# A change to a kernel

A Trainium2 kernel in raw Bass. Each change is traced through the code before it is run; then its result is given, and at the end why.

## The inputs

From the reference program:

~~~python
D_MODEL = 1024
BATCH = 1
SEQ = 512
DEPTH = 2
N_EVEN = (DEPTH + 1) // 2
N_ODD = DEPTH // 2
EPS = 1e-6
GDN_HEADS = D_MODEL // 256
GDN_DK = 128
GDN_DV = 128
GDN_CONV = 4
GDN_CHUNK = 64
SB_HEADS = D_MODEL // 128
SB_DH = 64
SB_BLOCK = 128
RET_HEADS = D_MODEL // 256
RET_DK = 256
RET_DV = 512
RET_CHUNK = 128
ROPE_BASE = 10000.0
FFN_HIDDEN = ((8 * D_MODEL // 3 + 255) // 256) * 256
GDN_QK = GDN_HEADS * GDN_DK
GDN_VW = GDN_HEADS * GDN_DV
SB_W = SB_HEADS * SB_DH
HYB_SPLITS = (GDN_QK, GDN_QK, GDN_VW, GDN_VW, GDN_HEADS, GDN_HEADS, SB_W, SB_W, SB_W)
HYB_IN = sum(HYB_SPLITS)
CONV_CH = 2 * GDN_QK + GDN_VW
MIX_W = GDN_VW + SB_W
RET_QK = RET_HEADS * RET_DK
RET_VW = RET_HEADS * RET_DV
RET_SPLITS = (RET_QK, RET_QK, RET_VW, RET_VW)
RET_IN = sum(RET_SPLITS)
HEAD_DIM = 64
MOBA_HEADS = 8
MOBA_BLOCK = 256
MOBA_TOPK = 3
MOBA_QCHUNK = 16
DIFF_HEADS = 4
DIFF_HEAD_DIM = 64
DIL_HEADS = 8
DIL_CONFIGS = ((128, 1), (512, 4), (2048, 16))
DIL_BLOCK = 128
def setup_inputs(seed=0):
    out = dict(first_inputs(seed))
    for name, value in second_inputs(seed + 1).items():
        if name != "x":
            out[name + "_2"] = value
    return out
def setup_inputs(seed=0):
    import zlib
    import numpy as np
    out = dict(_drawn_inputs(seed))
    spreads = {}
    factors = {'sb_q_norm': 5.977,
     'sb_k_norm': 6.518,
     'even_norm1_2': 3.061,
     'diff_subln_2': 4.568,
     'odd_norm1_2': 8.0,
     'mla_q_norm_2': 8.0,
     'mla_kv_norm_2': 8.0,
     'ffn_norm_2': 2.99,
     'ffn_conv_b_2': 4.285}
    for name, (base, spread) in spreads.items():
        noise = np.random.default_rng([zlib.crc32(name.encode()), seed]).standard_normal(out[name].shape)
        drawn = base * np.exp(spread * noise) if base else spread * noise
        out[name] = __import__('jax').numpy.asarray(drawn.astype(out[name].dtype))
    for name, factor in factors.items():
        out[name] = (out[name] * factor).astype(out[name].dtype)
    return out
~~~

## The kernel

This version passes the check below. Parts that the changes do not touch are left out, as marked.

~~~python
from contextlib import ExitStack
import numpy as np
import concourse.bass as bass
from concourse import mybir
F32 = mybir.dt.float32
F32R = mybir.dt.float32r
ALU = mybir.AluOpType
ACT = mybir.ActivationFunctionType
P = 128
T = 512
NEG = -1.0e30
ADD, SUB, MUL, MAX, MIN = ALU.add, ALU.subtract, ALU.mult, ALU.max, ALU.min
# ... lines 13 to 49 left out
class Line:
# ... lines 51 to 53 left out
    def up(self, signal, *event, by=1):
        sem = SHARED.get(signal, signal)
        self.n[sem] = self.n.get(sem, 0) + by
        if self.sems is None:
            assert self.events.setdefault(signal, (self.who, {}))[0] == self.who, signal
            assert event not in self.events[signal][1], (signal, event)
            self.events[signal][1][event] = self.n[sem]
            return None, by
        return self.sems[sem], by
# ... lines 63 to 65 left out
    def dma(self, signal, *event):
        return self.up(signal, *event, by=16)
    def wait_ge(self, signal, *event):
        if self.sems is None:
            return
        sem, count = SHARED.get(signal, signal), self.events[signal][1][event]
        if self.passed.get(sem, 0) < count:
            self.passed[sem] = count
            self.e.wait_ge(self.sems[sem], count)
class Memory:
    def __init__(self, nc, ctx, dram):
        self.nc, self.dram = nc, dram
# ... lines 78 to 85 left out
        with nc.sbuf_tensor("Rf", [P, 16 * T], F32) as self.Rf:
# ... lines 87 to 94 left out
        self.mod = sb("mod", 96)
        self.acol = sb("acol", 16)
        self.csil = sb("csil", 8)
# ... lines 98 to 100 left out
        self.ada = [sb(f"ada{i}", 256)[:, :] for i in range(2)]
        self.FN = 11040
        self.F = sb("F", self.FN)
        self.ps = [ctx.enter_context(nc.psum_tensor(f"ps{i}", [P, T], F32)) for i in range(8)]
        self.plan = slab_order()
        self.at = {(name, j): n for n, (name, j, _) in enumerate(self.plan)}
# ... lines 107 to 109 left out
    def k(self, name):
        i = CONST.index(name)
        return self.cst[:, i * P:(i + 1) * P]
# ... lines 113 to 122 left out
    def f(self, at, n=T):
# ... lines 124 to 131 left out
def sp_slab(e, s, m, n):
# ... lines 133 to 140 left out
    e.dma_start(m.raw[i][:, 0:size], m.dram[name][j]).then_inc(*s.dma(f"raw{i}", n))
# ... lines 142 to 158 left out
def mm(e, out, l, r, start=True, stop=True):
    return e.matmul(out, l, r, start=start, stop=stop, skip_group_check=True)
# ... lines 161 to 168 left out
def pe_tiles(e, s, m, n, banks, src, ready):
    s.wait_ge("wlo", n)
    hi, lo = m.w(n)
    kc = hi.shape[1]
    for k in range(kc):
        ready(k)
        for c, b in enumerate(banks):
            t = mm3(e, m.ps[b][:, :], hi[:, k, c * P:(c + 1) * P], lo[:, k, c * P:(c + 1) * P], *src(k), k == 0, k == kc - 1)
            if k == kc - 1:
                t.then_inc(*s.up("tile", n, c))
        if k < kc - 1:
            yield
    s.also("tile", n, "all")
# ... lines 182 to 191 left out
def act_x(e, s, m, st, n):
# ... lines 193 to 203 left out
    if st in NEXT:
        e.activation(m.h(n)[0], x, ACT.Copy, scale=m.col(NEXT[st], n)).then_inc(*s.up("h_hi", st, n))
def pool_x(e, s, m, st, n):
    if 0 < n < 6:
# ... lines 208 to 210 left out
        e.tensor_tensor(m.sacc[:, :], m.sacc[:, :], m.tmp[(n + 1) % 2], ADD).then_inc(*s.up("sacc", st, n))
# ... lines 212 to 217 left out
def pe_squares(e, s, m, st, bank):
    s.wait_ge("sacc", st, 5)
    mm(e, m.ps[bank][:, :], m.k("ones"), m.sacc[:, :], True, False)
    s.wait_ge("sq", st, 6)
    mm(e, m.ps[bank][:, :], m.k("ones"), m.tmp[1], False, False)
    s.wait_ge("sq", st, 7)
    mm(e, m.ps[bank][:, :], m.k("ones"), m.tmp[0], False, True).then_inc(*s.up("squares", st))
def pe_squares_by_token(e, s, m, st, bank):
    for c in range(4):
        for n, part in enumerate((m.sacc[:, :], m.tmp[1], m.tmp[0])):
            t = mm(e, m.ps[bank][:, c:c + 1], part[:, c * P:(c + 1) * P], m.k("ones")[:, 0:1], n == 0, n == 2)
    t.then_inc(*s.up("squares_tok", st))
def act_rsqrt(e, s, m, out, ps, scale, signal, *event):
    e.activation(out, ps, table(e, s, ACT.Ln), scale=scale, bias=m.eps[:, 0:1]).then_inc(*s.up(signal + "_ln", *event))
    s.wait_ge(signal + "_ln", *event)
    e.activation(out, out, table(e, s, ACT.Exp), scale=-0.5).then_inc(*s.up(signal, *event))
def act_rs(e, s, m, st, bank):
    s.wait_ge("squares", st)
    act_rsqrt(e, s, m, m.rs[:, :], m.ps[bank][:, :], 1.0 / 1024, "rs", st)
def act_rs_by_token(e, s, m, st, bank):
    s.wait_ge("squares_tok", st)
    act_rsqrt(e, s, m, m.acol[:, 12:16], m.ps[bank][:, 0:4], 1.0 / 1024, "rcol", st)
def dve_norm(e, s, m, st, gain):
    at, a = MOD[gain], m.acol[:, 0:8]
    slot = lambda n: m.f(m.FN - T * (n % 4 + 1))
    s.wait_ge("mod", *MOD_ALL[gain])
    e.tensor_scalar(a, m.mod[:, at + 8:at + 16], 1.0, None, ADD).then_inc(*s.up("acol", gain, 0))
# ... lines 245 to 248 left out
    for n in range(9):
# ... lines 250 to 257 left out
        if n and (n - 1) % 2 == 0:
            hi, lo = m.h(n - 1)
            s.wait_ge("h_hi", gain, n - 1)
            e.scalar_tensor_tensor(out=lo, in0=slot(n - 1), scalar=m.mod[:, at + n - 1:at + n], in1=hi.bitcast(F32), op0=ADD, op1=SUB).then_inc(*s.up("h_lo", gain, n - 1))
def act_norm(e, s, m, st, gain):
    at = MOD[gain]
    s.wait_ge("mod", *MOD_ALL[gain])
    for n in range(8):
        a, hi, b = m.f(m.FN - T * (n % 4 + 1)), m.h(n)[0], m.mod[:, at + n:at + n + 1]
# ... lines 267 to 276 left out
def h_ready(s, gain):
    def ready(k):
        s.wait_ge("h_lo_pool" if gain in MOD and k % 2 else "h_lo", gain, k)
    return ready
def dve_ada(e, s, m, w, acc, key):
    w = w.rearrange("p (k n) -> p k n", k=8)
    a = m.ada[acc][:, 0:w.shape[2]]
    for k in range(8):
        if k:
            s.wait_ge("ada_k", *key, k - 1)
            e.scalar_tensor_tensor(out=a, in0=w[:, k, :], scalar=m.csil[:, k:k + 1], in1=a, op0=MUL, op1=ADD).then_inc(*s.up("ada_k", *key, k))
        else:
            s.wait_ge("csil")
# ... lines 290 to 297 stand in the diff
def dve_ada_bias(e, s, m, col, n, bank, signal, key):
    s.wait_ge(signal, *key)
    e.tensor_tensor(m.mod[:, col:col + n], m.ps[bank][:, 0:n], m.col("adab", col, n), ADD).then_inc(*s.up("mod", *key))
FIRST = (0, 4, 1, 5, 2, 6, 3, 7)
ROW = 8192
def first_slab(m, j):
    if j < 4:
        a = m.f(2048 * j, 2048)
    else:
        a = m.E[:, 0:2048] if j == 4 else m.Rf[:, 2048 * (j - 5):2048 * (j - 4)]
    return a
def first_row(m, i):
    return m.f(ROW + 256 * (i % 2), 256)[0:1, :]
def sp_start(e, s, m):
    for n in range(4, 8):
        e.dma_start(m.xc(n), m.dram["x"][n]).then_inc(*s.dma(f"x_in{n}", n))
    for j in FIRST:
        if j == 3:
            sp_slab(e, s, m, 0)
        e.dma_start(first_slab(m, j), m.dram["ada0"][j]).then_inc(*s.dma(f"first{j}"))
    sp_slab(e, s, m, 1)
def act_start(e, s, m):
    e.dma_start(m.cols[:, :], m.dram["cols"]).then_inc(*s.dma("cols"))
    for n in range(4):
        e.dma_start(m.xc(n), m.dram["x"][n]).then_inc(*s.dma(f"x_in{n}", n))
    s.wait_ge("cols")
    s.wait_ge("eps")
    e.activation(m.csil[:, :], m.col("c", 0, 8), table(e, s, ACT.Silu)).then_inc(*s.up("csil"))
    for n in range(8):
        act_x(e, s, m, None, n)
    act_row(e, s, m, 0)
    act_rs(e, s, m, None, 0)
    act_row(e, s, m, 1)
# ... lines 331 to 338 stand in the diff
    s.wait_ge("mod_mm", i)
    if i >= 2:
        s.wait_ge("mod_turn", i - 2)
    e.activation(first_row(m, i), m.ps[1 + i % 2][0:1, 0:256], ACT.Copy).then_inc(*s.up("mod_row", i))
def act_start_norm(e, s, m, i):
    for n in (2 * i, 2 * i + 1):
        a, hi, b = m.f(m.FN - T * (n % 4 + 1)), m.h(n)[0], m.mod[:, n:n + 1]
        s.wait_ge("normed", "nm0", n)
        e.activation(hi, a, ACT.Identity, bias=b).then_inc(*s.up("h_hi", "nm0", n))
        if n % 2:
            s.wait_ge("h_hi", "nm0", n)
# ... lines 350 to 356 stand in the diff
            dve_slab(e, s, m, 0)
        elif what == "scale":
            s.wait_ge(f"first{4 + i}")
            if i >= 2:
                s.wait_ge("ada_sum", "first", i - 2)
            run(dve_ada(e, s, m, first_slab(m, 4 + i), i % 2, ("first", i)))
        else:
            dve_start_norm(e, s, m, i)
def dve_start_norm(e, s, m, i):
    slot = lambda n: m.f(m.FN - T * (n % 4 + 1))
    at, a = 2 * i, m.acol[:, 2 * i:2 * i + 2]
    dve_ada_bias(e, s, m, 8 + at, 2, 3 + i % 2, "ada_sum", ("first", i))
    s.wait_ge("mod_turn", i)
    e.tensor_tensor(m.mod[:, at:at + 2], m.ps[5 + i % 2][:, 0:2], m.col("adab", at, 2), ADD).then_inc(*s.up("mod", "shift", i))
    s.wait_ge("mod", "first", i)
    e.scalar_tensor_tensor(out=a, in0=m.mod[:, 8 + at:10 + at], scalar=1.0, in1=m.col("nm0", at, 2), op0=ADD, op1=MUL).then_inc(*s.up("acol", "nm0", i))
    s.wait_ge("acol", "nm0", i)
    s.wait_ge("mod", "shift", i)
# ... lines 375 to 384 left out
    e.scalar_tensor_tensor(out=lo, in0=slot(at), scalar=m.mod[:, at:at + 1], in1=hi.bitcast(F32), op0=ADD, op1=SUB).then_inc(*s.up("h_lo", "nm0", at))
def pool_start(e, s, m):
    e.dma_start(m.cst[:, :], m.dram["const"]).then_inc(*s.dma("const"))
    e.memset(m.eps[:, 0:1], 1.0e-6)
    e.memset(m.eps[:, 1:2], 1.0).then_inc(*s.up("eps"))
    for n in range(8):
        pool_x(e, s, m, None, n)
    pool_norm(e, s, m, "nm0")
def pe_start(e, s, m):
# ... lines 394 to 400 stand in the diff
            pe_squares(e, s, m, None, 0)
        elif what == "shift":
            s.wait_ge(f"first{i}")
            if i >= 2:
                s.wait_ge("mod_row", i - 2)
            w = first_slab(m, i).rearrange("p (k n) -> p k n", k=8)
            for k in range(8):
# ... lines 408 to 423 stand in the diff
MOD_GATE = {"hyb": ("h", 23), "s0": ("f", 3), "ret": ("f", 27), "s1": ("f", 27)}
MOD_ALL = {"nm0": ("first", 7), "nf0": ("h", 39), "nm1": ("f", 27), "nf1": ("f", 27)}
def dve_residual(e, s, m, st, slab, c, n, bank, gate, event):
    s.wait_ge("tile", slab, c)
    if gate is not None:
        s.wait_ge("mod", *MOD_GATE[st])
    x, ps = m.xc(n), m.ps[bank][:, :]
    if gate is None:
        e.tensor_tensor(x, ps, x, ADD).then_inc(*s.up("x", *event))
    else:
        e.scalar_tensor_tensor(out=x, in0=ps, scalar=m.mod[:, gate + n:gate + n + 1], in1=x, op0=MUL, op1=ADD).then_inc(*s.up("x", *event))
def pe_ffn(e, s, m, st):
    name, l, conv = FFN[st]
    ready = h_ready(s, {"s0": "nf0", "s1": "nf1", "c0": "even", "c1": "odd"}[st])
    for half in range(2):
        for j in range(11):
# ... lines 440 to 446 left out
            run(pe_tiles(e, s, m, n, (b, b + 1), m.h, ready))
# ... lines 448 to 453 left out
        for n in range(8):
            slab = m.at[f"{name}out{half}", n]
            pe_ffn_ada(e, s, m, st, slab)
# ... lines 457 to 465 left out
            run(pe_tiles(e, s, m, slab, (4 + n % 3,), m.o, act_ready))
# ... lines 467 to 502 left out
def dve_ffn(e, s, m, st):
    name, l, conv = FFN[st]
    for half in range(2):
# ... lines 506 to 516 left out
        for n in range(8):
            slab = m.at[f"{name}out{half}", n]
            dve_ffn_ada(e, s, m, st, slab)
            dve_slab(e, s, m, slab + 1)
            if half and n:
                dve_x(e, s, m, st, n - 1)
            dve_residual(e, s, m, st, slab, 0, n, 4 + n % 3, GATE[st], (st, n) if half else (st, "half", n))
    dve_x(e, s, m, st, 7)
def dve_ffn_unit(e, s, m, st, u):
# ... lines 526 to 528 left out
    if conv:
# ... lines 530 to 539 left out
        e.tensor_scalar(c, g, w[2], m.col(f"fcb{l}", u), MUL, ADD).then_inc(*s.up("conv_k", st, u, 0))
# ... lines 541 to 552 left out
def pool_ffn(e, s, m, st):
    name, l, conv = FFN[st]
    for u in range(22):
        if st == "s1" and u == 0:
            e.dma_start(m.f(TOEP, 640)[0:34, :], m.dram["onehot"]).then_inc(*s.dma("onehot"))
            e.dma_start(m.f(TOEP + 640, 20)[0:34, :], m.dram["relb"]).then_inc(*s.dma("relb"))
# ... lines 559 to 565 left out
        if st == "s1" and u == 6:
            s.wait_ge("bias_row", 1)
            e.dma_start(m.dram["toep"], m.f(TOEP + 1280, 640)[0:20, :].unsqueeze(1).to_broadcast([20, P, 640])).then_inc(*s.dma("toep"))
    for n in range(8):
        pool_x(e, s, m, st, n)
def sp_ffn(e, s, m, st):
    name = FFN[st][0]
    first = m.at[name + "in", 0]
    for n in range(first, first + 38):
        sp_slab(e, s, m, n + 2)
        if st == "s0":
            i = n - first
            for k in ((0, 1, 2) if i == 0 else (i + 2,)):
                if k < len(ADA_F):
                    if k >= 3:
                        s.wait_ge("ada_k", "f", k - 3, 7)
                    l, j = ADA_F[k]
                    e.dma_start(m.f(2048 * (k % 3), 2048), m.dram[f"ada{l}"][j]).then_inc(*s.dma(f"ada_in{k % 3}", k))
def dve_ffn_ada(e, s, m, st, n):
# ... lines 585 to 590 left out
    if i < len(ADA_F):
        s.wait_ge(f"ada_in{i % 3}", i)
        if i >= 2:
            s.wait_ge("ada_sum", "f", i - 2)
        run(dve_ada(e, s, m, m.f(2048 * (i % 3), 2048), i % 2, ("f", i)))
def pe_ffn_ada(e, s, m, st, n):
    i = n - m.at["fs0in", 0] - 1
    if st == "s0" and 0 <= i < len(ADA_F):
        if i:
            s.wait_ge("mod", "f", i - 1)
# ... lines 601 to 616 left out
        run(pe_tiles(e, s, m, m.at[name, j], [mix_bank(st, j, c) for c in range(2)], m.o, ready))
# ... lines 618 to 648 left out
def pe_tok(e, s, m, n, banks, free, first=0, width=256):
# ... lines 650 to 661 left out
def pe_ret(e, s, m):
    ready = h_ready(s, "nm1")
    for h in range(4):
# ... lines 665 to 671 left out
        def v_free(j):
            def free(t):
# ... lines 674 to 699 left out
        for j in range(2):
            b = 4 + 2 * j
            run(pe_tiles(e, s, m, m.at["retg", 2 * h + j], (b, b + 1), m.h, ready))
            if j == 0:
                s.wait_ge("o_acc", h, 3)
                s.wait_ge("g", "ret", 4 * h)
                mm(e, m.ps[4][:, :], m.k("ones"), m.f(R_M1)).then_inc(*s.up("o_sq", h))
# ... lines 707 to 801 left out
            e.tensor_tensor(o, o, m2, MUL).then_inc(*s.up("on", "ret", 4 * h + d))
        if h % 2:
            dve_mix_out(e, s, m, "ret", f"reto{h // 2}", *(() if h == 3 else ("half",)))
def pool_ret(e, s, m):
    s.wait_ge("ada_k", "f", 27, 7)
    e.dma_start(m.f(R_COS), m.dram["rcos"]).then_inc(*s.dma("rcos"))
    e.dma_start(m.f(R_SIN), m.dram["rsin"]).then_inc(*s.dma("rsin"))
    m1, m2 = m.f(R_M1), m.f(R_M2)
    for h in range(4):
        if h:
            s.wait_ge("a", h - 1, 3)
        e.dma_start(m.f(R_DM), m.dram["rdec"][h]).then_inc(*s.dma("rdec", h))
        for n in range(2):
# ... lines 815 to 820 left out
            e.tensor_tensor(x2, x2, m1, ADD).then_inc(*s.up("rot", h, 2 * n + 1))
        for d in range(1, 4):
# ... lines 823 to 825 left out
            e.tensor_tensor(m1, m1, m2, ADD).then_inc(*s.up("o_acc", h, d))
# ... lines 827 to 841 left out
        self.key, self.slot, self.stat = key, slot, stat
        self.before, self.slot_before, self.pt_before = before, slot_before, pt_before
    def p(self, m, c=None):
        at = self.slot * 1280
        return m.f(at, 1280) if c is None else m.f(at + POFF[c], (c + 1) * P)
    def st(self, m, i, c=None):
        at = A_ST + 16 * self.stat + 4 * i
        return m.f(at, 4) if c is None else m.f(at + c, 1)
def pe_scores(e, s, m, g, pieces):
    for c in (3, 2, 0, 1):
# ... lines 852 to 858 left out
        t.then_inc(*s.up("score", *g.key, c))
def dve_scores(e, s, m, g, bias):
# ... lines 861 to 863 left out
    for c in (3, 2, 0, 1):
        b, o = PLACE[c]
        s.wait_ge("score", *g.key, c if c != 2 else 0)
        e.tensor_tensor_reduce(out=g.p(m, c), in0=m.ps[b][:, o:o + (c + 1) * P], in1=bias[:, 384 - 128 * c:512], scale=1.0, scalar=-3.0e38,
                               op0=ADD, op1=MAX, accum_out=g.st(m, 0, c)).then_inc(*s.up("smax", *g.key, c))
        s.wait_ge("smax", *g.key, c)
        e.tensor_scalar(g.st(m, 1, c), g.st(m, 0, c), -1.0, None, MUL).then_inc(*s.up("nmax", *g.key, c))
def act_scores(e, s, m, g):
    for c in (3, 2, 0, 1):
        s.wait_ge("nmax", *g.key, c)
        e.activation(g.p(m, c), g.p(m, c), table(e, s, ACT.Exp), bias=g.st(m, 1, c), accum_out=g.st(m, 2, c)).then_inc(*s.up("pexp", *g.key, c))
def dve_recip(e, s, m, g):
    for c in range(4):
        s.wait_ge("pexp", *g.key, c)
    e.reciprocal(g.st(m, 3), g.st(m, 2)).then_inc(*s.up("rden", *g.key))
    s.wait_ge("rden", *g.key)
def dve_weights(e, s, m, g):
    for c in range(4):
        e.tensor_scalar(g.p(m, c), g.p(m, c), g.st(m, 3, c), None, MUL).then_inc(*s.up("weights", *g.key, c))
def pe_turn(e, s, m, g):
    for c in (3, 2, 1, 0):
        if c >= 2 and g.pt_before:
            s.wait_ge("pt_act" if c == 3 else "pt_dve", *g.pt_before, c - 2)
        elif c < 2:
            s.wait_ge("pt_act" if c == 1 else "pt_dve", *g.key, c + 2)
        s.wait_ge("weights", *g.key, c)
        for i in range(c + 1):
            t = e.transpose(m.ps[5 + (c + 1) % 2][:, i * P:(i + 1) * P], g.p(m, c)[:, i * P:(i + 1) * P], m.k("ident"))
        t.then_inc(*s.up("turned", *g.key, c))
def pt_of(m):
    return m.f(A_PT, 2048).rearrange("p (c t) -> p c t", c=4)
def turned_out(e, s, m, g, c, by, copy):
    if g.pt_before:
        s.wait_ge("pv", *g.pt_before)
    s.wait_ge("turned", *g.key, c)
    copy(pt_of(m)[:, 0:c + 1, c * P:(c + 1) * P], m.ps[5 + (c + 1) % 2][:, 0:(c + 1) * P].rearrange("p (s t) -> p s t", t=P)).then_inc(*s.up(by, *g.key, c))
# ... lines 900 to 905 left out
def pe_values(e, s, m, g, value, out):
    for c in range(4):
        s.wait_ge("pt_act" if c % 2 else "pt_dve", *g.key, c)
# ... lines 909 to 911 left out
    t.then_inc(*s.up("pv", *g.key))
# ... lines 913 to 920 left out
def h64_group(st, h):
    key = lambda i: (st, i) if i >= 0 else None
# ... lines 923 to 936 left out
def pe_h64(e, s, m, st):
    qk, v, bias, follow, prev = H64[st]
    ready = h_ready(s, prev)
    values = m.f(A_V, 2048).rearrange("p (c n) -> p c n", c=4)
    for what, i in h64_order():
# ... lines 942 to 951 left out
        elif what == "v":
            def free(t):
# ... lines 954 to 976 left out
    for what, i in h64_order():
# ... lines 978 to 996 left out
def act_tok(e, s, m, st, n, j, values):
    for t in (1, 3):
        s.wait_ge("tile", n, t)
        e.activation(values[:, t, 256 * j:256 * j + 256], m.ps[TOK_BANKS[t]][:, 0:256], ACT.Copy, scale=m.acol[:, 12 + t:13 + t]).then_inc(*s.up("v_act", st, j, t))
# ... lines 1001 to 1012 left out
    for what, i in h64_order():
# ... lines 1014 to 1038 left out
def load_bias(e, s, m, slot, signal, head, *event):
    e.dma_start(slot, bass.AP(m.dram["toep"].tensor, head * P * 640 + 127, [[639, P], [1, T]])).then_inc(*s.dma(signal, *event))
# ... lines 1041 to 1051 left out
    for what, i in h64_order():
        if what in ("qk", "v", "next"):
# ... lines 1054 to 1056 left out
def diff_group(h, n):
    key = lambda i, k: ("diff", i, k) if i >= 0 else None
    before = key(h, 0) if n else (key(h - 1, 1) or ("even", 7))
# ... lines 1060 to 1074 left out
def pe_diff(e, s, m):
    ready = h_ready(s, "s1")
    values = m.f(A_V, 2048).rearrange("p (c n) -> p c n", c=4)
    for what, i in diff_order():
# ... lines 1079 to 1083 left out
        elif what == "v":
            def free(t):
# ... lines 1086 to 1109 left out
        else:
# ... lines 1111 to 1113 left out
            mm(e, m.ps[0][:, :], m.k("ones"), m.tmp[0]).then_inc(*s.up("o_sq", "diff", i))
# ... lines 1115 to 1119 left out
    for what, i in diff_order():
# ... lines 1121 to 1140 left out
def dve_diff(e, s, m):
# ... lines 1142 to 1150 left out
    e.scalar_tensor_tensor(out=ls[:, 4:5], in0=ls[:, 2:3], scalar=LAM_INIT, in1=ls[:, 3:4], op0=ADD, op1=SUB).then_inc(*s.up("lam"))
    s.wait_ge("lam")
    for what, i in diff_order():
# ... lines 1154 to 1162 left out
        elif what == "a":
# ... lines 1164 to 1173 left out
            for c in range(4):
                s.wait_ge("weights", *g1.key, c)
                e.scalar_tensor_tensor(out=g0.p(m, c), in0=g0.p(m, c), scalar=g0.st(m, 3, c), in1=g1.p(m, c), op0=MUL, op1=SUB).then_inc(*s.up("weights", *g0.key, c))
# ... lines 1177 to 1189 left out
def pool_diff(e, s, m):
    s.wait_ge("score", "even", 7, 1)
    e.dma_start(m.f(D_LAM, 256), m.dram["dlam"]).then_inc(*s.dma("dlam"))
# ... lines 1193 to 1203 left out
    for what, i in diff_order():
        if what in ("qk", "v"):
# ... lines 1206 to 1209 left out
    before = ("mla", h - 1) if h else None
# ... lines 1211 to 1218 left out
def pe_mla(e, s, m):
    ready = h_ready(s, "c0")
# ... lines 1221 to 1230 left out
    mm(e, m.ps[5][:, :], m.k("ones"), m.f(M_KN)).then_inc(*s.up("lk_sum"))
# ... lines 1232 to 1262 left out
def pe_mla_up(e, s, m, p):
    q, kv = m.at["mluq", p], m.at["mlukv", p]
    def ready(k):
        s.wait_ge("lq_lo", k)
    if p == 0:
        s.wait_ge("lk_in", 0)
        s.wait_ge("lk_in", 1)
        banks, turn, keys = (0, 1, 2), 3, (4, 5)
    else:
        s.wait_ge("mv", 0, 3)
        s.wait_ge("kn", 0, 1)
        banks, turn, keys = (0, 1, 5), 6, (7, 5)
    run(pe_tiles(e, s, m, q, banks, lambda k: (m.r(16 + 2 * k), m.r(17 + 2 * k)), ready))
    s.wait_ge("rope_x", p)
    mm(e, m.ps[turn][:, :], m.k("perm"), m.tmp[1]).then_inc(*s.up("rope_turn", p))
# ... lines 1278 to 1329 left out
def act_mla_up(e, s, m, p):
# ... lines 1331 to 1335 left out
    for n in range(2):
        s.wait_ge("tile", q, n)
        e.activation(m.f(M_QN + T * n), m.ps[n][:, :], ACT.Copy, scale=M_SCALE).then_inc(*s.up("qn", p, n))
    s.wait_ge("tile", q, 2)
    e.activation(m.tmp[1], m.ps[5 if p else 2][:, :], ACT.Copy, scale=M_SCALE).then_inc(*s.up("rope_x", p))
# ... lines 1341 to 1346 left out
def dve_mla(e, s, m):
# ... lines 1348 to 1378 left out
    e.tensor_tensor(kr, kr, xs, ADD).then_inc(*s.up("kr", 2))
# ... lines 1380 to 1396 left out
def dve_mla_up(e, s, m, p):
# ... lines 1398 to 1406 left out
    e.tensor_tensor(qr, qr, x, ADD).then_inc(*s.up("rope", p, 2))
# ... lines 1408 to 1411 left out
def pool_mla(e, s, m):
    s.wait_ge("score", "odd", 5, 1)
    e.dma_start(m.f(M_COS), m.dram["mcos"]).then_inc(*s.dma("mcos"))
    e.dma_start(m.f(M_SIN), m.dram["msin"]).then_inc(*s.dma("msin"))
    e.dma_start(m.f(M_CAU), m.dram["causal"]).then_inc(*s.dma("causal"))
# ... lines 1417 to 1428 left out
DELTA = [(2, 3), (4, 7)]
def step(work, mark=None, beside=""):
    times = lambda text: [(w.split(":")[0], float(w.split(":")[1])) for w in text.split()]
    return times(work), mark, times(beside)
def pre_steps(h):
    for j in range(2):
        tap = " dve:0.7" if j else ""
        yield step("pe:1.4", ("slab", "gdn", 2 * h + j), "act:1.7" + tap)
# ... lines 1437 to 1439 left out
        yield step("act:1.2", ("free",))
    for work in ("dve:2.7", "act:5", "pe:1.7", "act:3.9", "dve:1.5"):
        yield step(work)
def head_steps(h):
# ... lines 1444 to 1457 left out
    yield step("act:0.6", ("done", "inverse", h))
# ... lines 1459 to 1464 left out
GATE_STEPS = ("pe:5.6", "dve:0.7", "pe:0.6", "dve:0.6", "act:2.2", "dve:0.9", "pe:0.5", "dve:0.6", "act:0.9", "dve:0.3")
def gate_steps():
    marks = {0: ("slab", "ab", 0), 1: ("free",), len(GATE_STEPS) - 1: ("done", "gates")}
    for n, work in enumerate(GATE_STEPS):
        yield step(work, marks.get(n), "act:1.7 dve:2.1" if n == 0 else "")
def delta_steps(first):
    for h in (first, first + 2):
        yield from pre_steps(h)
        yield from head_steps(h)
def stick_steps():
    for j in range(2):
        yield step("pe:2.9", ("slab", "sbv", j), "act:1.7 dve:0.4")
        yield step("pe:2.9", None, "dve:2.1 act:0.4")
        yield step("pe:2.9", None, "dve:0.4")
        yield step("pe:2.9 act:0.4", ("free",))
    for p in range(4):
        yield step("pe:1.4", ("slab", "sbqk", p), "act:1.7")
# ... lines 1482 to 1484 left out
        yield step("act:2.4", ("free",))
        for work in ("pe:0.9", "act:1.4", "pe:0.9", "act:1.4", "dve:0.7"):
            yield step(work)
        for h in (2 * p, 2 * p + 1):
            yield step("pe:1.5 act:1", ("six", "sb_z", h, 1))
            yield step("pe:0.7 act:0.6", ("six", "sb_z", h, 3))
            for work in ("dve:1.5", "act:2.6", "dve:1.5"):
                yield step(work)
            yield step("dve:0.9", None, "pool:1.5")
            yield step("pe:2.2")
            yield step("pe:1.3", ("six", "sb_sub", h, 1), "dve:1.3")
            yield step("pe:0.7")
            yield step("pe:0.3 dve:0.7", ("six", "sb_sub", h, 3))
            yield step("act:1.3")
            yield step("pe:2.2")
# ... lines 1500 to 1515 stand in the diff
            return False
        mark = chains[i][at[i]][1] or ("",)
        return not (held and mark[0] == "slab") and (mark[0] != "needs" or mark[1:] in done)
    while any(n < len(c) for n, c in zip(at, chains)):
        start = {i: max(ready[i], free[chains[i][at[i]][0][0][0]]) for i in range(5) if able(i)}
        soon = min(start.values()) + 0.7
        i = max((i for i in start if start[i] <= soon), key=lambda i: left[i])
        work, mark, beside = chains[i][at[i]]
        if mark and mark[0] == "slab":
            slabs.append(mark[1:])
            held = True
        elif mark and mark[0] == "six":
            before[mark[1:]] = last
            last = mark[1:]
        elif mark and mark[0] == "done":
            done.add(mark[1:])
        elif mark and mark[0] == "free":
            held = False
        now = start[i]
        for engine, us in beside:
            free[engine] = max(free[engine], now) + us
        for engine, us in work:
            free[engine] = now = max(free[engine], now) + us
            now += 0.15
            left[i] -= us
        ready[i] = now
# ... lines 1542 to 1545 left out
def merged(*chains):
    for i in HYBRID:
        next(chains[i])
    for c in chains:
        assert next(c, "end") == "end"
def six_free(s, *event):
    if BANK6[event]:
        s.wait_ge(*BANK6[event])
# ... lines 1554 to 1566 left out
def gdn_bufs(m, h):
    return [m.f(T * n) for n in range(4)] if h % 2 == 0 else [m.f(4 * T), m.f(5 * T), m.Rf[:, 6 * T:7 * T], m.Rf[:, 7 * T:8 * T]]
def gdn_u(m, h):
    if h % 2 == 0:
        return [m.f(H_U + T * n) for n in range(7)] + [m.rs[:, :]]
    raw = [m.raw[2][:, T * n:T * n + T] for n in range(4)]
    return [m.Rf[:, 14 * T:15 * T], raw[0], raw[1], m.Rf[:, 15 * T:16 * T], raw[2], raw[3], m.E[:, H_M:H_M + T], m.sacc[:, :]]
def quarters(a):
    return a.rearrange("p (c n) -> p c n", c=4)
def chunk(a, c):
    return a[:, c * P:(c + 1) * P]
def pe_gdn_pre(e, s, m, h):
    ready, banks, u = h_ready(s, "nm0"), DELTA[h % 2], gdn_u(m, h)
# ... lines 1580 to 1586 stand in the diff
        s.wait_ge("l2_sq", h, n)
        if h == 1 and n == 1:
            s.wait_ge("token_gate", 6)
            s.wait_ge("token_gate_act", 6)
        mm(e, m.ps[banks[n]][:, :], m.k("ones"), (u[0], u[6])[n]).then_inc(*s.up("l2_sum", h, n))
    yield from steps(3)
def act_gdn_pre(e, s, m, h):
    bufs, u = gdn_bufs(m, h), gdn_u(m, h)
# ... lines 1595 to 1623 left out
def dve_conv(e, s, m, h, i, k):
# ... lines 1625 to 1629 left out
    else:
        s.wait_ge("conv", h, i, k - 1)
        e.scalar_tensor_tensor(out=out[:, k:], in0=a[:, 0:T - k], scalar=w, in1=out[:, k:], op0=MUL, op1=ADD).then_inc(*s.up("conv", h, i, k))
# ... lines 1633 to 1661 left out
def pe_gdn_gates(e, s, m):
    n = m.at["ab", 0]
    pe_dense_free(s, m, n)
    run(pe_tiles(e, s, m, n, (0,), m.h, h_ready(s, "nm0")))
# ... lines 1666 to 1673 left out
    mm(e, m.ps[7][:, 48:64], m.k("ones"), gate(m, "g")).then_inc(*s.up("token_gate_sum"))
    yield from steps(4)
def act_gdn_gates(e, s, m):
    act_slab(e, s, m, m.at["ab", 0] + 1)
    ab = quarters(m.f(H_SM + 192, 32))
    yield from steps(4)
    s.wait_ge("token_gate", 1)
    e.activation(gate(m, "t1"), gate(m, "t1"), table(e, s, ACT.Exp)).then_inc(*s.up("token_gate_act", 0))
    s.wait_ge("token_gate_act", 0)
    e.activation(gate(m, "t1"), gate(m, "t1"), table(e, s, ACT.Ln), bias=m.eps[:, 1:2]).then_inc(*s.up("token_gate_act", 1))
    e.activation(gate(m, "t2"), m.col("alog", 0, 16), table(e, s, ACT.Exp)).then_inc(*s.up("token_gate_act", 2))
    e.activation(quarters(gate(m, "beta")), ab[:, :, 4:8], table(e, s, ACT.Exp), scale=-1.0).then_inc(*s.up("token_gate_act", 3))
    yield from steps(4)
    s.wait_ge("token_gate", 4)
    e.activation(gate(m, "eg"), gate(m, "gc"), table(e, s, ACT.Exp)).then_inc(*s.up("token_gate_act", 4))
    s.wait_ge("token_gate", 6)
    e.activation(gate(m, "kd"), gate(m, "gl"), table(e, s, ACT.Exp)).then_inc(*s.up("token_gate_act", 5))
    e.activation(gate(m, "egl"), m.ps[7][:, 48:64], table(e, s, ACT.Exp)).then_inc(*s.up("token_gate_act", 6))
    yield from steps(2)
def dve_gdn_gates(e, s, m):
# ... lines 1694 to 1703 left out
    e.tensor_tensor(quarters(gate(m, "a")), quarters(ab)[:, :, 0:4], quarters(m.col("dtb", 0, 16)), ADD).then_inc(*s.up("token_gate", 0))
# ... lines 1705 to 1708 left out
    e.scalar_tensor_tensor(out=gate(m, "t1"), in0=gate(m, "a"), scalar=0.0, in1=gate(m, "t1"), op0=MAX, op1=ADD).then_inc(*s.up("token_gate", 2))
# ... lines 1710 to 1713 left out
    e.tensor_scalar(gate(m, "beta"), gate(m, "beta"), 1.0, None, ADD).then_inc(*s.up("beta", 0))
# ... lines 1715 to 1730 left out
def pe_gdn_head(e, s, m, h):
# ... lines 1732 to 1734 left out
    A, B = [m.ps[i] for i in DELTA[h % 2]]
# ... lines 1736 to 1811 left out
    mm(e, A[:, :], m.k("ones"), kdec).then_inc(*s.up("go_sum", h))
    yield from steps(4)
def act_gdn_head(e, s, m, h):
# ... lines 1815 to 1817 left out
    A, B = [m.ps[i] for i in DELTA[h % 2]]
# ... lines 1819 to 1827 left out
    for c in range(4):
        t = e.activation(chunk(kbg, c), chunk(A, c), ACT.Copy, scale=gate_col(m, "bg", c, h))
# ... lines 1830 to 1838 left out
    e.activation(kT, B[:, :], ACT.Copy, scale=-1.0).then_inc(*s.up("nw", h))
# ... lines 1840 to 1843 left out
        e.activation(vn[c % 2], A[:, 0:P], ACT.Copy).then_inc(*s.up("vn", h, c))
        yield from steps(3 if c < 3 else 2)
    s.wait_ge("po", h, 3)
    e.activation(kdec, B[:, :], ACT.Square).then_inc(*s.up("go_sq", h))
    e.activation(qT, B[:, :], ACT.Copy, scale=m.col("gdnn")).then_inc(*s.up("go_t", h))
    yield from steps(2)
    s.wait_ge("go_sum", h)
    act_rsqrt(e, s, m, vb, A[:, :], 1.0 / 128, "go_rs", h)
# ... lines 1852 to 1858 stand in the diff
    qT, kT, vT, sg = gdn_bufs(m, h)
    tmp, kbT, qdT, kbg, kdec, vb, M1, dec = gdn_u(m, h)
    S = M1[:, 0:P]
    A, B = [m.ps[i] for i in DELTA[h % 2]]
    lvl = lambda v: m.f(H_LM + v * P, P).unsqueeze(1).to_broadcast([P, 4, P])
    idb = m.k("ident").unsqueeze(1).to_broadcast([P, 4, P])
    yield
    s.wait_ge("decay", h)
# ... lines 1867 to 1869 left out
    for c in range(4):
        t = e.scalar_tensor_tensor(out=chunk(dec, c), in0=chunk(A, c), scalar=gate_col(m, "ng", c, h), in1=m.k("negc"), op0=ADD, op1=ADD)
# ... lines 1872 to 1891 left out
    e.tensor_tensor(dec, B[:, :], dec, MUL).then_inc(*s.up("at", h))
# ... lines 1893 to 1912 left out
    for c in range(4):
        yield from steps(3)
        if c < 3:
            s.wait_ge("kv", h, c)
            if c:
                s.wait_ge("state", h, c - 1)
                t = e.scalar_tensor_tensor(out=S, in0=S, scalar=gate_col(m, "egl", c, h), in1=A[:, P:2 * P], op0=MUL, op1=ADD)
# ... lines 1920 to 1931 left out
def pool_gdn_head(e, s, m, h):
    qT, kT = gdn_bufs(m, h)[0:2]
    Ms = (gdn_u(m, h)[6], kT)
    lvl = lambda v: m.f(H_LM + v * P, P).unsqueeze(1).to_broadcast([P, 4, P])
# ... lines 1936 to 1951 left out
def steps(n):
    for _ in range(n):
        yield
def delta_chain(first, pre, head):
    for h in (first, first + 2):
        yield from pre(h)
        yield from head(h)
def pe_gdn(e, s, m, first):
    return delta_chain(first, lambda h: pe_gdn_pre(e, s, m, h), lambda h: pe_gdn_head(e, s, m, h))
def act_gdn(e, s, m, first):
    return delta_chain(first, lambda h: act_gdn_pre(e, s, m, h), lambda h: act_gdn_head(e, s, m, h))
def dve_gdn(e, s, m, first):
    return delta_chain(first, lambda h: dve_gdn_pre(e, s, m, h), lambda h: dve_gdn_head(e, s, m, h))
def pool_gdn(e, s, m, first):
    if first == 0:
        e.dma_start(m.f(H_LM, 7 * P), m.dram["levels"]).then_inc(*s.dma("levels"))
    return delta_chain(first, lambda h: steps(PRE_STEPS), lambda h: pool_gdn_head(e, s, m, h))
# ... lines 1969 to 1977 left out
def pe_stick(e, s, m):
    ready, v = h_ready(s, "nm0"), stick_values(m)
    for j in range(2):
        n = m.at["sbv", j]
        pe_dense_free(s, m, n)
        def free(t):
# ... lines 1984 to 2043 left out
def act_stick(e, s, m):
# ... lines 2045 to 2053 left out
    for p in range(4):
# ... lines 2055 to 2060 left out
        for i in range(2):
            s.wait_ge("tile", n, i)
            e.activation(m.tmp[i], m.ps[i][:, :], ACT.Square).then_inc(*s.up("sb_sq", p, i))
            e.activation(m.f((H_Q, H_K)[i]), m.ps[i][:, :], ACT.Copy, scale=m.col(("sbq", "sbk")[i])).then_inc(*s.up("sb_t", p, i))
# ... lines 2065 to 2071 left out
        for hh in range(2):
# ... lines 2073 to 2075 left out
            for c in range(4):
                s.wait_ge("sb_score", h, c)
                e.activation(stick_z(m, c), m.ps[5 + c % 2][:, 0:T - c * P], ACT.Copy, scale=0.125).then_inc(*s.up("sb_z", h, c))
# ... lines 2079 to 2095 left out
def dve_stick(e, s, m):
# ... lines 2097 to 2106 left out
    for p in range(4):
# ... lines 2108 to 2117 left out
        for hh in range(2):
# ... lines 2119 to 2127 left out
            e.scalar_tensor_tensor(out=sp, in0=z, scalar=0.0, in1=sp, op0=MAX, op1=ADD).then_inc(*s.up("sb_sp", h, 1))
# ... lines 2129 to 2147 left out
def pool_stick(e, s, m):
    for j in range(2):
        yield from steps(4)
    for p in range(4):
        yield from steps(14)
        for h in (2 * p, 2 * p + 1):
            yield from steps(5)
            s.wait_ge("sb_sp", h, 1)
            for c in range(4):
                a = stick_z(m, c)[:, 0:P]
                t = e.tensor_tensor(a, a, m.k("negs"), ADD)
            t.then_inc(*s.up("sb_negs", h))
            yield from steps(9)
def sp_stick(e, s, m):
    for j in range(2):
        sp_slab(e, s, m, m.at["sbv", j] + 2)
        yield from steps(4)
    for p in range(4):
# ... lines 2166 to 2207 stand in the diff
    pe_dense_free(s, m, m.at["hybo", 0])
    def ready(k):
        if k < 4:
            s.wait_ge("o_lo", "hyb", k)
        else:
            s.wait_ge("sb_lo", 2 * k - 7)
    return ready
def slab_order():
# ... lines 2216 to 2232 left out
        for what, j in h64_order():
# ... lines 2234 to 2249 left out
def even_ready(s):
    def ready(k):
        if k < 4:
            s.wait_ge("o_lo_dve", "even", k)
        else:
            s.wait_ge("o_lo", "even", k)
    return ready
def odd_ready(s):
    def ready(k):
        s.wait_ge("o_lo_dve", "odd", k)
    return ready
# ... lines 2261 to 2279 left out
def act_all(e, s, m):
# ... lines 2281 to 2298 left out
    for n in range(1, 8, 2):
        s.wait_ge("final", n)
        e.dma_start(m.dram["out"][n], m.xc(n)).then_inc(*s.dma("out1", n))
# ... lines 2302 to 2343 left out
def sp_all(e, s, m):
# ... lines 2345 to 2358 left out
    for n in range(0, 8, 2):
        s.wait_ge("final", n)
        e.dma_start(m.dram["out"][n], m.xc(n)).then_inc(*s.dma("out0", n))
# ... lines 2362 to 2368 left out
        for who, program in (("pe", pe_all), ("act", act_all), ("dve", dve_all), ("pool", pool_all), ("sp", sp_all)):
# ... lines 2370 to 2390 left out
    I, J = i[:, None], i[None, :]
# ... lines 2392 to 2494 left out
def kernel(**inputs):
# ... lines 2496 to 2500 left out
    dram, arrays = {}, {}
    for name, v in given.items():
        arrays[f"in_{name}"] = v
        dram[name] = nc.dram_tensor(f"in_{name}", v.shape, F32, kind="ExternalInput").ap()
    dram["toep"] = nc.dram_tensor("toep", [20, P, 640], F32, kind="Internal").ap()
    dram["out"] = nc.dram_tensor("out_0", [8, P, T], F32, kind="ExternalOutput").ap()
# ... lines 2507 to 2509 left out
~~~

## The check

Each version is built for the chip and then run in the instruction-level simulator with its race detector on. The run must end, and the outputs must be finite and agree with the reference within bounds. A version can fail by a data race, a semaphore race, a deadlock, NaN or inf, wrong values, a read of memory that it has not written, or a refusal by the build. The simulator fills memory that was never written with NaN and refuses most reads of bytes that still belong to an earlier tile. The race detector takes semaphore waits and drains, with what follows from them, as order. Queue order serves between TensorE's matmuls and transposes, except in the row-tile case below; on another engine it does not order a compute instruction's write after an earlier compute instruction's read, whatever the distance. It also counts as data races, when nothing orders them, two engines on one PSUM bank and 32-partition quadrant, reads included; two matmuls from different row tiles of one tiling mode into one bank and quadrant; and two Pool instructions in which different Q7 cores both read or both write the same 16 partitions, the cores being counted from each operand's start partition. A wait on an engine's compute instruction covers its earlier compute instructions. Most reads of SBUF or PSUM bytes last written under another tensor's name are refused, padding included.

## Change 1, to the kernel above

~~~diff
--- before.py
+++ after.py
@@ -290,8 +290,8 @@
             e.tensor_scalar(a, w[:, 0, :], m.csil[:, 0:1], None, MUL).then_inc(*s.up("ada_k", *key, 0))
         if k == 3:
             yield
-def pe_ada(e, s, m, acc, n, bank, key):
-    s.wait_ge("ada_k", *key, 7)
+def pe_ada(e, s, m, acc, n, bank, key, done="ada_k"):
+    s.wait_ge(done, *key, 7)
     for c in range(n):
         t = mm(e, m.ps[bank][:, c:c + 1], m.ada[acc][:, c * P:(c + 1) * P], m.k("ones")[:, 0:1])
     t.then_inc(*s.up("ada_sum", *key))
@@ -331,8 +331,8 @@
     act_start_norm(e, s, m, 0)
     act_row(e, s, m, 2)
     act_start_norm(e, s, m, 1)
+    act_start_norm(e, s, m, 2)
     act_slab(e, s, m, 0)
-    act_start_norm(e, s, m, 2)
     act_row(e, s, m, 3)
     act_start_norm(e, s, m, 3)
 def act_row(e, s, m, i):
@@ -350,7 +350,7 @@
             e.activation(a, a, ACT.Identity, bias=b).then_inc(*s.up("h_sum", "nm0", n))
 def dve_start(e, s, m):
     s.wait_ge("cols")
-    for what in ("scale 0", "scale 1", "norm 0", "scale 2", "norm 1", "slab 0", "norm 2", "scale 3", "norm 3"):
+    for what in ("scale 0", "scale 1", "norm 0", "scale 2", "norm 1", "norm 2", "slab 0", "scale 3", "norm 3"):
         what, i = what.split()
         i = int(i)
         if what == "slab":
@@ -394,7 +394,7 @@
     s.wait_ge("const")
     s.wait_ge("csil")
     for what in ("shift 0", "squares 0", "shift 1", "scale 0", "turn 0", "shift 2", "scale 1", "turn 1", "scale 2", "turn 2",
-                 "shift 3", "scale 3", "turn 3"):
+                 "shift 3"):
         what, i = what.split()
         i = int(i)
         if what == "squares":
@@ -408,16 +408,27 @@
                 t = mm(e, m.ps[1 + i % 2][0:1, 0:256], m.csil[:, k:k + 1], w[:, k, :], k == 0, k == 7)
             t.then_inc(*s.up("mod_mm", i))
         elif what == "scale":
-            if i >= 2:
-                s.wait_ge("mod", "first", i - 2)
-            pe_ada(e, s, m, i % 2, 2, 3 + i % 2, ("first", i))
+            pe_start_scale(e, s, m, i)
         else:
-            if i >= 2:
-                s.wait_ge("mod", "shift", i - 2)
-            s.wait_ge("mod_row", i)
-            for c in range(2):
-                t = mm(e, m.ps[5 + i % 2][:, c:c + 1], first_row(m, i)[:, c * P:(c + 1) * P], m.k("ones")[0:1, 0:1])
-            t.then_inc(*s.up("mod_turn", i))
+            pe_start_turn(e, s, m, i)
+def pe_start_scale(e, s, m, i):
+    if i >= 2:
+        s.wait_ge("mod", "first", i - 2)
+    pe_ada(e, s, m, i % 2, 2, 3 + i % 2, ("first", i))
+def pe_start_turn(e, s, m, i):
+    if i >= 2:
+        s.wait_ge("mod", "shift", i - 2)
+    s.wait_ge("mod_row", i)
+    for c in range(2):
+        t = mm(e, m.ps[5 + i % 2][:, c:c + 1], first_row(m, i)[:, c * P:(c + 1) * P], m.k("ones")[0:1, 0:1])
+    t.then_inc(*s.up("mod_turn", i))
+def pe_start_end(e, s, m, ready):
+    def first_ready(k):
+        if k == 4:
+            pe_start_scale(e, s, m, 3)
+            pe_start_turn(e, s, m, 3)
+        ready(k)
+    return first_ready
 FFN = {"s0": ("fs0", 0, False), "s1": ("fs1", 1, False), "c0": ("fc0", 0, True), "c1": ("fc1", 1, True)}
 T1, T2, CS, GS, TOEP = 6144, 7168, 8192, 9216, 0
 ADA_F = [(0, j) for j in range(20, 24)] + [(1, j) for j in range(24)]
@@ -1500,16 +1511,14 @@
             yield step("act:0.6", ("needs", "inverse", 3) if p == 3 else None)
             yield step("dve:0.7")
 def ada_steps():
-    for j in range(16, 41):
-        yield step("pe:0.2 dve:0.2", ("six", "mod", "h", j - 1) if j > 16 else None)
-        if j < 40:
-            yield step("dve:1.8")
-            yield step("dve:1.8")
+    for j in range(16, 40):
+        yield step("pool:4.9")
+        yield step("pe:0.2 dve:0.2 dma:3.4", ("six", "mod", "h", j))
 def hybrid_order():
     chains = [list(delta_steps(0)), list(delta_steps(1)), list(stick_steps()), list(ada_steps()), list(gate_steps())]
     left = [sum(us for work, _, _ in c for _, us in work) for c in chains]
     left[4] += max(left)
-    at, ready, free = [0] * 5, [0.0, 1.0, 1.0, 1.0, 1.0], {"pe": 0.0, "act": 0.0, "dve": 0.0, "pool": 0.0}
+    at, ready, free = [0] * 5, [0.0, 1.0, 1.0, 13.0, 1.0], {"pe": 0.0, "act": 0.0, "dve": 0.0, "pool": 0.0, "dma": 0.0}
     order, slabs, before, held, last, done = [], [], {}, False, None, set()
     def able(i):
         if at[i] == len(chains[i]):
@@ -1580,7 +1589,10 @@
     for j in range(2):
         n = m.at["gdn", 2 * h + j]
         pe_dense_free(s, m, n)
-        yield from pe_tiles(e, s, m, n, (0, 1), m.h, ready)
+        if n == 0:
+            yield from pe_tiles(e, s, m, n, (0, 1), m.h, pe_start_end(e, s, m, ready))
+        else:
+            yield from pe_tiles(e, s, m, n, (0, 1), m.h, ready)
         yield from steps(2)
     yield from steps(2)
     for n in range(2):
@@ -1852,7 +1864,7 @@
     yield from steps(2)
     s.wait_ge("go", h, 1)
     if h == 2:
-        s.wait_ge("ada_k", "h", 39, 7)
+        s.wait_ge("ada_h", "h", 39, 7)
     e.activation(m.o(h)[0], qT, ACT.Copy).then_inc(*s.up("o_hi", "hyb", h))
     yield
 def dve_gdn_head(e, s, m, h):
@@ -2166,42 +2178,52 @@
         sp_slab(e, s, m, m.at["sbqk", p] + 2)
         yield from steps(14 + 2 * STICK_STEPS)
 def pe_ada_chain(e, s, m):
-    for j in range(16, 41):
+    for j in range(16, 40):
+        yield
         if j > 16:
-            if j > 17:
-                s.wait_ge("mod", "h", j - 2)
-            six_free(s, "mod", "h", j - 1)
-            pe_ada(e, s, m, (j - 1) % 2, 1, 6, ("h", j - 1))
-        yield from steps(3 if j < 40 else 1)
+            s.wait_ge("mod", "h", j - 1)
+        six_free(s, "mod", "h", j)
+        pe_ada(e, s, m, j % 2, 1, 6, ("h", j), "ada_h")
+        yield
 def dve_ada_chain(e, s, m):
-    for j in range(16, 41):
-        if j > 16:
-            dve_ada_bias(e, s, m, j - 1, 1, 6, "ada_sum", ("h", j - 1))
+    for j in range(16, 40):
         yield
-        if j < 40:
-            s.wait_ge("ada_in", j)
-            if j >= 18:
-                s.wait_ge("ada_sum", "h", j - 2)
-            yield from dve_ada(e, s, m, m.Rf[:, 4 * T:6 * T], j % 2, ("h", j))
-            yield
+        dve_ada_bias(e, s, m, j, 1, 6, "ada_sum", ("h", j))
+        yield
+def pool_ada_chain(e, s, m):
+    w = m.Rf[:, 4 * T:6 * T].rearrange("p (k n) -> p k n", k=8)
+    for j in range(16, 40):
+        s.wait_ge("ada_in", j)
+        e.tensor_tensor(w, w, m.csil[:, :].unsqueeze(2).to_broadcast([P, 8, P]), MUL).then_inc(*s.up("ada_h", "h", j, 0))
+        for i, n in ((1, 4), (2, 2)):
+            s.wait_ge("ada_h", "h", j, i - 1)
+            e.tensor_tensor(w[:, 0:n, :], w[:, 0:n, :], w[:, n:2 * n, :], ADD).then_inc(*s.up("ada_h", "h", j, i))
+        s.wait_ge("ada_h", "h", j, 2)
+        s.wait_ge("ada_sum", *(("h", j - 2) if j >= 18 else ("first", 3)))
+        e.tensor_tensor(m.ada[j % 2][:, 0:P], w[:, 0, :], w[:, 1, :], ADD).then_inc(*s.up("ada_h", "h", j, 7))
+        yield
+        yield
 def sp_ada_chain(e, s, m):
     for j in range(16, 40):
-        if j > 16:
-            s.wait_ge("ada_k", "h", j - 1, 7)
-        else:
+        if j == 16:
             s.wait_ge("mod_mm", 3)
             s.wait_ge("ada_k", "first", 3, 7)
-        e.dma_start(m.Rf[:, 4 * T:6 * T], m.dram["ada0h"][j - 16]).then_inc(*s.dma("ada_in", j))
-        yield from steps(3)
-    yield
+            sp_ada(e, s, m, j)
+        yield
+        if j < 39:
+            s.wait_ge("ada_h", "h", j, 7)
+            sp_ada(e, s, m, j + 1)
+        yield
+def sp_ada(e, s, m, j):
+    e.dma_start(m.Rf[:, 4 * T:6 * T], m.dram["ada0h"][j - 16]).then_inc(*s.dma("ada_in", j))
 def pe_hybrid(e, s, m):
     merged(pe_gdn(e, s, m, 0), pe_gdn(e, s, m, 1), pe_stick(e, s, m), pe_ada_chain(e, s, m), pe_gdn_gates(e, s, m))
 def act_hybrid(e, s, m):
-    merged(act_gdn(e, s, m, 0), act_gdn(e, s, m, 1), act_stick(e, s, m), steps(73), act_gdn_gates(e, s, m))
+    merged(act_gdn(e, s, m, 0), act_gdn(e, s, m, 1), act_stick(e, s, m), steps(48), act_gdn_gates(e, s, m))
 def dve_hybrid(e, s, m):
     merged(dve_gdn(e, s, m, 0), dve_gdn(e, s, m, 1), dve_stick(e, s, m), dve_ada_chain(e, s, m), dve_gdn_gates(e, s, m))
 def pool_hybrid(e, s, m):
-    merged(pool_gdn(e, s, m, 0), pool_gdn(e, s, m, 1), pool_stick(e, s, m), steps(73), steps(len(GATE_STEPS)))
+    merged(pool_gdn(e, s, m, 0), pool_gdn(e, s, m, 1), pool_stick(e, s, m), pool_ada_chain(e, s, m), steps(len(GATE_STEPS)))
 def sp_hybrid(e, s, m):
     merged(sp_gdn(e, s, m, 0), sp_gdn(e, s, m, 1), sp_stick(e, s, m), sp_ada_chain(e, s, m), sp_gdn_gates(e, s, m))
 def hyb_ready(s, m):
~~~

### Trace

1. Hunks in order.
   - `pe_ada` gains `done`.
   - `act_start` puts norm 2 before slab 0. `dve_start` does the same.
   - `pe_start` loses "scale 3" and "turn 3".
   - Those two become helpers, called at k == 4 of slab 0 (banks 4, 6 beside 0, 1).
   - `ada_steps` has 48 steps using "pool" and "dma", chain start 13.0.
   - `act_gdn_head` waits `ada_h` at h == 2.
   - The ada chains: the sum moves to Pool in `Rf[:, 4T:6T]`, result in `m.ada[j % 2]`. SP issues DMA j+1 in the second step. `act_hybrid` has `steps(48)`.

2. Start-phase order. PE reaches turn 2, then shift 3.
   - Turn 2 needs `mod_row` 2, and ACT does row 2 before norm 1.
   - DVE norm 2 needs `ada_sum` first 2 and `mod_turn` 2, both issued by PE before slab 0.
   - ACT norm 2 needs `normed` 4, 5 from DVE norm 2, which no longer follows DVE slab 0. Neither printed norm routine waits on a slab.
   - ACT then does slab 0 and row 3. Row 3 needs `mod_mm` 3 (PE start) and `mod_turn` 1. No cycle here.

3. Does slab 0 deadlock on the moved work?
   - For k = 0..3, `ready` needs h_lo of norms 0 and 1.
   - At k = 4 `pe_start_scale(3)` waits `mod` first 1 and `ada_k` first 3,7. DVE scale 3 needs `first7` and `ada_sum` first 1, neither of them later on PE.
   - Turn 3 waits `mod` shift 1 and `mod_row` 3, both reachable.
   - k = 4, 5 come from norm 2; k = 6, 7 from norm 3, which needs exactly the `ada_sum` 3 and `mod_turn` 3 just issued.
   - Closed by `if k == 4:` preceding `ready(k)`.

4. Banks of slab 0. `pe_tiles` writes 0 and 1 at k = 0 without having waited on `mod_row` 3.
   - Bank 1 was last read by ACT row 2 (`m.ps[1 + i % 2]`, i = 2). Turn 2 waited on `mod_row` 2.
   - Bank 0 was read by `act_rs`, earlier on ACT than row 2, so the same wait covers it.
   - Row 3 reads bank 2, which slab 0 does not touch. The first printed rewrite of bank 2 is `l2_sum`, after PE's wait on `mod_row` 3.
   - Bank 4 is rewritten after `mod` first 1 and bank 6 after `mod` shift 1.
   - DVE's norm 3 reads of banks 4 and 6 precede h_lo 6, which PE awaits at k = 6, before chains 1 to 3 use those banks.
   - An accumulation in banks 0/1 is not disturbed by matmuls in 4 and 6: the Trainium skill's PSUM page limits the clearing of written bits to the bank written.

5. `first_row(m, 3)` at F 8448..8703 is now read later. Who could overwrite it?
   - ACT and DVE pre-work follows `tile`, after k = 4 on PE.
   - Pool's `levels` DMA is issued after `pool_norm`, which handles the odd tiles including 7. DVE norm 3 waits `mod_turn` 3 before tile 7 exists. Part of `pool_norm` is left out, but the data it must consume forces that order.

6. Is slab 0 surely `gdn 0`, and may the ada chain enter before k = 4?
   - In `hybrid_order` chain 0 starts at 0.0 and the next at 1.0. `soon` = 0.7, so chain 0 opens first and `held` blocks other slabs.
   - With 1.4 + 0.15 per step, k = 4 falls near 6.2. Chain 3 first enters at 13.0, and its PE step comes no earlier than about 18.
   - Pool at j = 16 waits `ada_sum` first 3, already ahead in the PE queue. A Pool block before it would have been a deadlock; the 13.0 closes it.

7. Step counts.
   - `ada_steps`: 24 × 2 = 48.
   - PE and DVE: yield, work, yield. Pool: work, yield, yield. SP: (DMA 16) yield, (wait, next DMA) yield. ACT: `steps(48)`.
   - Nothing follows the last yield, so `assert next(c, "end") == "end"` holds.
   - First trip: A16 has DMA 16 and the Pool sum; B16 has PE `ada_sum` 16, DVE `mod` 16, SP DMA 17.
   - Middle j = 28: Pool needs `ada_sum` 26, from B26. Last j = 39: SP skips the DMA by `if j < 39`. Every wait looks to an earlier or same step.
   - `six` marks use ("mod","h",j), j = 16..39, matching `six_free(s, "mod", "h", j)`.

8. Pool arithmetic and legality.
   - `w` is [128, 8, 128] in SBUF; `csil` [128, 8] is broadcast on the last dim to the same shape. GpSimd touches no PSUM, and all operands start at partition 0.
   - Product, 0:4 += 4:8, 0:2 += 2:4, then w0 + w1 gives all eight terms.
   - Consecutive Pool instructions are not a barrier between cores, and the race detector wants waits. Those are `ada_h` 0, 1 and 2, present before each successor.
   - `csil` is ordered through `ada_in` 16: SP waited `ada_k` first 3, behind DVE's wait on `csil`.

9. Reuse of `m.ada`.
   - Pool j = 16 writes ada[0] and j = 17 writes ada[1], both after `ada_sum` first 3. PE is past its reads of both there and had waited on DVE's writes.
   - Later j wait on `ada_sum` j-2. PE waits `ada_h` j,7.
   - In the FFN, DVE writes ada[0] and ada[1] at i = 0, 1 without its own wait. DVE's bias step for h 39 already waited `ada_sum` h 39, which closes PE's reads and Pool's writes.

10. Reuse of `Rf[:, 4T:6T]`.
    - DMA 16 follows DVE's scale 3 and so scale 2, which read it. DMA j+1 waits `ada_h` j,7, behind all Pool accesses of j.
    - Pool waits `ada_in` j before that, so only one increment of `ada_in` is in flight.
    - ACT's `m.o(2)` write waits `ada_h` h 39,7.

11. Could that ACT wait deadlock now that the ada chain is slower?
    - Each j costs about 4.9 + 0.4 + 3.4 + 0.6 = 9.3, so 24 trips end near 236 in the model; the old chain took roughly 110.
    - If head 2 ended earlier in HYBRID, ACT would block while PE work queued ahead of `pe_ada` might need ACT.
    - `head_steps` is mostly left out, so the position cannot be computed. Two heads with slabs, gates, stick competing on PE/ACT/DVE plausibly reach beyond 236, while Pool and dma are almost free for chain 3. It stays an open risk.

12. Names. Printed waits on `ada_k` with "h" are all replaced. `ada_h` is incremented only by Pool, so the owner assertion in `up` holds. It adds one semaphore; the total is in left-out lines.

13. Weighing. No printed line gives a certain fault. The riskiest new access is slab 0 into bank 1 ahead of row 3, closed by turn 2's `s.wait_ge("mod_row", i)`. The remaining doubt is the ACT wait of step 11, a deadlock if realised. The forecast is a pass.

Verdict before the run: it passes the check (chance of passing: 77 in 100).

### Result

The version passed the check.

## Why change 1 passed

A near version was refused by the build:

~~~text
ValueError: I-21262: Engine Pool is invalid for TensorScalarPtr instruction. Must be DVE. A scalar_tensor_tensor runs only on the Vector engine (DVE), and the compiler refuses the program. Use nc.vector.scalar_tensor_tensor
  line 2349, in pool_all: pool_hybrid(e, s, m)
  line 2228, in pool_hybrid: merged(pool_gdn(e, s, m, 0), pool_gdn(e, s, m, 1), pool_stick(e, s, m), pool_ada_chain(e, s, m), steps(len(GATE_STEPS)))
  line 1557, in merged: next(chains[i])
  line 2202, in pool_ada_chain: t = e.scalar_tensor_tensor(out=a, in0=w[:, k, :], scalar=m.csil[:, k:k + 1], in1=a, op0=MUL, op1=ADD)
~~~

From that version to this one:

~~~diff
--- before.py
+++ after.py
@@ -1513,5 +1513,5 @@
 def ada_steps():
     for j in range(16, 40):
-        yield step("pool:3.6")
+        yield step("pool:4.9")
         yield step("pe:0.2 dve:0.2 dma:3.4", ("six", "mod", "h", j))
 def hybrid_order():
@@ -1519,5 +1519,5 @@
     left = [sum(us for work, _, _ in c for _, us in work) for c in chains]
     left[4] += max(left)
-    at, ready, free = [0] * 5, [0.0, 1.0, 1.0, 1.0, 1.0], {"pe": 0.0, "act": 0.0, "dve": 0.0, "pool": 0.0, "dma": 0.0}
+    at, ready, free = [0] * 5, [0.0, 1.0, 1.0, 13.0, 1.0], {"pe": 0.0, "act": 0.0, "dve": 0.0, "pool": 0.0, "dma": 0.0}
     order, slabs, before, held, last, done = [], [], {}, False, None, set()
     def able(i):
@@ -2194,14 +2194,12 @@
     w = m.Rf[:, 4 * T:6 * T].rearrange("p (k n) -> p k n", k=8)
     for j in range(16, 40):
-        a = m.ada[j % 2][:, 0:P]
         s.wait_ge("ada_in", j)
+        e.tensor_tensor(w, w, m.csil[:, :].unsqueeze(2).to_broadcast([P, 8, P]), MUL).then_inc(*s.up("ada_h", "h", j, 0))
+        for i, n in ((1, 4), (2, 2)):
+            s.wait_ge("ada_h", "h", j, i - 1)
+            e.tensor_tensor(w[:, 0:n, :], w[:, 0:n, :], w[:, n:2 * n, :], ADD).then_inc(*s.up("ada_h", "h", j, i))
+        s.wait_ge("ada_h", "h", j, 2)
         s.wait_ge("ada_sum", *(("h", j - 2) if j >= 18 else ("first", 3)))
-        for k in range(8):
-            if k:
-                s.wait_ge("ada_h", "h", j, k - 1)
-                t = e.scalar_tensor_tensor(out=a, in0=w[:, k, :], scalar=m.csil[:, k:k + 1], in1=a, op0=MUL, op1=ADD)
-            else:
-                t = e.tensor_scalar(a, w[:, 0, :], m.csil[:, 0:1], None, MUL)
-            t.then_inc(*s.up("ada_h", "h", j, k))
+        e.tensor_tensor(m.ada[j % 2][:, 0:P], w[:, 0, :], w[:, 1, :], ADD).then_inc(*s.up("ada_h", "h", j, 7))
         yield
         yield
~~~

The most fragile spot is the weight sum moved from DVE to Pool. On DVE it was `scalar_tensor_tensor`, multiplying by `m.csil[:, k:k + 1]` and adding in one instruction. The near version kept that instruction on Pool, and the build refused it: "A scalar_tensor_tensor runs only on the Vector engine (DVE)". That rule comes from the message; no Trainium skill page is needed for it.

This version replaces it with `e.tensor_tensor(w, w, m.csil[:, :].unsqueeze(2).to_broadcast([P, 8, P]), MUL)` and three additions over halves of 8, 4 and 2 rows. All are `tensor_tensor` with SBUF operands, and they keep all eight products. The product overwrites the loaded weights, so the next load must come later: SP holds it with `s.wait_ge("ada_h", "h", j, 7)`. Each addition also waits for the Pool instruction of that sum before it, the product waits on `ada_in`, and the last addition waits on `ada_sum` before it rewrites `m.ada[j % 2]`.

On a chip. No chip run of this version is shown, and a pass in the simulator leaves that open.

The trace in hindsight. The forecast was right. Step 8 decided it: it found the tree complete and waited, though it called it legal from memory and partitions without testing which instructions Pool accepts. Step 6 is false in "A Pool block before it would have been a deadlock": slab 0 needs `pool_norm`, which precedes the Pool chain, so a blocked Pool does not stop k = 4. The danger is PE reaching `s.wait_ge(done, *key, 7)` for j = 16 before it issues scale 3. By the model that PE step falls no earlier than 18.05 against about 6.2; with start 1.0 and `pool:4.9` it would fall at 6.05 (not run). Steps 2, 5, 6 and 11 rest partly on left-out lines. The pass settles the doubt of step 11 for the simulator, and the semaphore total of step 12.

To carry over. When a fused multiply-add moves from DVE to Pool, check that Pool accepts that instruction, and that any in-place replacement is finished before the next load into its buffer.
